# A change to a kernel

A Trainium2 kernel in raw Bass. Each change is traced through the code before it is run; then its result is given, and at the end why.

## The inputs

From the reference program:

~~~python
D_MODEL = 1024
BATCH = 1
SEQ = 256
DEPTH = 2
N_MEM = 256
CONV_WIDTH = D_MODEL
CONV_KERNEL = 31
DIFF_HEADS = 8
DIFF_HEAD_DIM = D_MODEL // DIFF_HEADS // 2
ATTN_WIDTH = DIFF_HEADS * 2 * DIFF_HEAD_DIM
IN_COLS = 2 * CONV_WIDTH + 3 * ATTN_WIDTH + 2 * D_MODEL
Q_BLOCK = 128
ROPE_THETA = 10000.0
X_HEADS = 4
X_HEAD_DIM = D_MODEL // X_HEADS
N_GROUPS = 4
EXPERTS_PER_GROUP = 8
N_EXPERTS = N_GROUPS * EXPERTS_PER_GROUP
TOP_K = 2
EXPERT_FF = D_MODEL // 2
MOE_BLOCK = 128
RMS_EPS = 1e-6
LN_EPS = 1e-5
kernel_name = 'hybrid_conformer_diffattn_hmoe_encoder'
_drawn_inputs = setup_inputs
def setup_inputs(seed: int = 0) -> dict:
    key = jax.random.key(seed)
    ks = iter(jax.random.split(key, 40))
    def w(shape, fan_in):
        return jax.random.normal(next(ks), shape, jnp.float32) * (fan_in ** -0.5)
    def gain(shape):
        return 1.0 + 0.02 * jax.random.normal(next(ks), shape, jnp.float32)
    def small(shape, s):
        return s * jax.random.normal(next(ks), shape, jnp.float32)
    L, D = DEPTH, D_MODEL
    return {
        'x': jax.random.normal(next(ks), (BATCH, SEQ, D), jnp.float32),
        'mem': jax.random.normal(next(ks), (BATCH, N_MEM, D), jnp.float32),
        'positions': jnp.broadcast_to(jnp.arange(SEQ, dtype=jnp.int32), (BATCH, SEQ)),
        'norm_mix_g': gain((L, D)),
        'w_in': w((L, D, IN_COLS), D),
        'conv_dw': w((L, CONV_KERNEL, CONV_WIDTH), CONV_KERNEL),
        'conv_db': small((L, CONV_WIDTH), 0.02),
        'conv_ln_g': gain((L, CONV_WIDTH)),
        'conv_ln_b': small((L, CONV_WIDTH), 0.02),
        'w_conv_out': w((L, CONV_WIDTH, D), CONV_WIDTH),
        'lam_q1': small((L, DIFF_HEAD_DIM), 0.1),
        'lam_k1': small((L, DIFF_HEAD_DIM), 0.1),
        'lam_q2': small((L, DIFF_HEAD_DIM), 0.1),
        'lam_k2': small((L, DIFF_HEAD_DIM), 0.1),
        'subln_g': gain((L, 2 * DIFF_HEAD_DIM)),
        'w_attn_out': w((L, ATTN_WIDTH, D), ATTN_WIDTH),
        'w_out': w((L, D, D), D),
        'norm_mem_g': gain((L, D)),
        'norm_x_g': gain((L, D)),
        'w_xq': w((L, D, D), D),
        'w_xkv': w((L, D, 2 * D), D),
        'w_xo': w((L, D, D), D),
        'norm_ffn_g': gain((L, D)),
        'w_group': w((L, D, N_GROUPS), D),
        'b_group': small((L, N_GROUPS), 0.01),
        'w_router': w((L, D, N_EXPERTS), D),
        'b_router': small((L, N_EXPERTS), 0.01),
        'w1': w((L, N_EXPERTS, D, EXPERT_FF), D),
        'w3': w((L, N_EXPERTS, D, EXPERT_FF), D),
        'w2': w((L, N_EXPERTS, EXPERT_FF, D), EXPERT_FF),
        'final_norm_g': gain((D,)),
    }
def setup_inputs(seed=0):
    import zlib
    import numpy as np
    out = dict(_drawn_inputs(seed))
    spreads = {}
    factors = {'norm_x_g': 5.616, 'b_group': 3.303, 'final_norm_g': 2.925}
    for name, (base, spread) in spreads.items():
        noise = np.random.default_rng([zlib.crc32(name.encode()), seed]).standard_normal(out[name].shape)
        drawn = base * np.exp(spread * noise) if base else spread * noise
        out[name] = __import__('jax').numpy.asarray(drawn.astype(out[name].dtype))
    for name, factor in factors.items():
        out[name] = (out[name] * factor).astype(out[name].dtype)
    return out
~~~

## The kernel

This version passes the check below. Parts that the changes do not touch are left out, as marked.

~~~python
import math
from contextlib import ExitStack
import numpy as np
import concourse.bass as bass
from concourse import mybir
P = 128
F32 = mybir.dt.float32
F32R = mybir.dt.float32r
I32 = mybir.dt.int32
ALU = mybir.AluOpType
ACT = mybir.ActivationFunctionType
AX = mybir.AxisListType
LAYERS = 2
T = 256
TT = T // P
D = 1024
DC = D // P
# ... lines 18 to 22 left out
GROUPS = 4
PER_GROUP = 8
EXPERTS = GROUPS * PER_GROUP
FF = D // 2
FC = FF // P
SLAB = 512
RING = 6
PAIRS = EXPERTS // 2
# ... lines 31 to 36 stand in the diff
K_WR = DC * ROWS
K_RB = K_WR + DC * NR
K_SUB = K_RB + NR
K_LAM = K_SUB + 1
K_XG = K_LAM + 1
NPK = K_XG + DC
C_ID = 0
C_TRI = C_ID + P
C_MEAN = C_TRI + P
C_IOTA = C_MEAN + P
C_THR = C_IOTA + CAP
C_DESC = C_THR + MAX_PASSES - 1
# ... lines 49 to 56 left out
PROD = 3 * TURNS // 2
C_FWD = C_OML + LAYERS
C_INV = C_FWD + 3 * 2 * PROD
C_TAPS = C_INV + 2 * P
NCON = C_TAPS + 2 * PROD
# ... lines 62 to 65 left out
SIN_MAX = 3.1415925
# ... lines 67 to 69 left out
EXTRA_SLOT = 9
FIRST_PAIRS = [(6, 7, 4, 8, 3, 2), (0, 1, 5, EXTRA_SLOT, 6, 7)]
PAIR_SLOTS = [(5, 6, 7, 4, 8, 2), (3, 0, 1, 5, 6, 7), (4, 8, 2, 3, 0, 1)]
KINDS = len(PAIR_SLOTS)
TRIPLES = PAIRS // KINDS
UP_HALF = 4
UPS = 2 * UP_HALF
PER_PAIR = UPS + 4
LAND = 2
QUARTERS = 4
SPLITS = 4
NQ = QUARTERS * len(SLABS)
BANKS = 8
# ... lines 83 to 98 left out
def banks_of_jobs():
    where, used, at = {}, [0] * BANKS, [-1] * BANKS
# ... lines 101 to 105 left out
        elif job in pairs("ct"):
            banks = (0, 2, 3, 4)
        elif job in ("v.2", "v.3") or job.startswith("gate"):
# ... lines 109 to 114 left out
        at[b] = n
# ... lines 116 to 118 left out
WHERE, USED = banks_of_jobs()
EARLY_IN = [sum(WHERE[j][0] == b for j in EARLY_JOBS) for b in range(BANKS)]
UNFREED = ("router0", "router1", "rank", "counts")
def last_quarters():
    at = {}
# ... lines 124 to 133 left out
def bank(job):
    return WHERE[job][0]
def turn(job):
    return WHERE[job][1]
class Chain:
    def __init__(self, eng, sem):
        self.eng, self.sem, self.n = eng, sem, 0
    def note(self, ins):
        ins.then_inc(self.sem, 1)
        self.n += 1
        return self.n
    def after(self, n):
        self.eng.wait_ge(self.sem, n)
    def link(self, ins):
        self.after(self.note(ins))
def constants():
# ... lines 150 to 164 left out
    for t in range(P):
        cos, sin = np.cos(angle * t) * 2 / PERIOD, np.sin(angle * t) * 2 / PERIOD
        back = np.concatenate([cos + sin, sin, -cos])
        c[0:PROD, C_INV + t] = back[0:PROD]
        c[0:PROD, C_INV + P + t] = back[PROD:]
        c[PROD, C_INV + t] = 1.0
# ... lines 171 to 177 stand in the diff
    c[:, C_INVF] = np.exp(step * (p % HALF).astype(np.float32) / np.float32(HALF))
    c[:, C_MLO] = (p // CAP) % 2 == 0
    c[:, C_MHI] = (p // CAP) % 2 == 1
# ... lines 181 to 184 left out
def encoder(nc, consts, x, mem, positions, norm_mix_g, w_in, conv_dw, conv_db, conv_ln_g, conv_ln_b, w_conv_out,
            lam_q1, lam_k1, lam_q2, lam_k2, subln_g, w_attn_out, w_out, norm_mem_g, norm_x_g, w_xq, w_xkv, w_xo,
            norm_ffn_g, w_group, b_group, w_router, b_router, w1, w3, w2, final_norm_g, out):
    with ExitStack() as ctx:
        def sb(name, shape, dt=F32):
            return ctx.enter_context(nc.sbuf_tensor(name, shape, dt))
        def sem(name):
            return ctx.enter_context(nc.semaphore(name))
        ring = sb("ring", [P, RING, DC * SLAB])
        ring_at = nc.sbuf_base - RING * DC * SLAB * 4
        h_u = sb("h_u", [P, 2, TT * D])
        h = h_u[:, 0, :].rearrange("p (s d) -> p s d", s=TT)
        uT = h_u[:, 1, :].rearrange("p (c t) -> p c t", c=DC)
        big = sb("big", [P, 7, DC * T])
# ... lines 199 to 208 stand in the diff
        sqo = sb("sqo", [P, ATTN_STEPS // 4, P])
        tail = sb("tail", [P, 2 * T + SLAB + FC * 2 * CAP])
        ps = ctx.enter_context(nc.psum_tensor("ps", [P, 8, SLAB], F32))
        quarter_bytes = 2 * DC * P * 4
        operand_bytes = DC * T * 4
        wsplit = nc.alloc_sbuf_tensor_at("weight_split", [P, SPLITS, 2, DC * P], F32R,
                                         offset=ring_at + LAND * DC * SLAB * 4).ap()
        xsplit = nc.alloc_sbuf_tensor_at("operand_split", [P, 4, DC, T], F32R,
                                         offset=ring_at + LAND * DC * SLAB * 4 + SPLITS * quarter_bytes).ap()
# ... lines 218 to 243 left out
        xqT = chunks(4)
        gate_a = chunks(5)
        o_all = big[:, 6, :].rearrange("p (s e) -> p s e", s=ATTN_STEPS)
# ... lines 247 to 254 stand in the diff
        rb = cur[:, K_RB:K_SUB]
        sub_col = cur[:, K_SUB:K_SUB + 1]
        neglam = cur[:, K_LAM:K_LAM + 1]
        expert_gain = cur[:, K_XG:NPK]
# ... lines 259 to 269 left out
        E = wk(0, 2, 2, T)
# ... lines 271 to 277 left out
        ss = small[:, 82:84]
# ... lines 279 to 289 left out
        roff = [0]
        def rt(*shape):
            n = int(np.prod(shape))
            a = rbuf[:, roff[0]:roff[0] + n]
            roff[0] += n
            if len(shape) == 1:
                return a
# ... lines 297 to 325 stand in the diff
        spread = rt(TT, 2, 2, CAP)
        xe = rt(DC, 2 * CAP)
        up_t = rt(FC, 2, CAP)
        y_sb = sqo[:].rearrange("p g e -> p (g e)")
        rbuf = tail
        roff[0] = 0
# ... lines 332 to 334 left out
        up_in = [sem(f"up_slabs_landed_kind_{t}") for t in range(KINDS)]
        down_in = [sem(f"down_slabs_landed_kind_{t}") for t in range(KINDS)]
        first_up_in = [sem(f"up_slabs_landed_pair_{n}") for n in range(2)]
        first_down_in, second_down_in = sem("down_slabs_landed_pair_0"), [sem(f"down_halves_{k}_landed_pair_1") for k in range(2)]
        last_up_in = [sem(f"last_up_halves_{k}_landed") for k in range(2)]
        last_down_in = [sem(f"last_down_halves_{k}_landed") for k in range(2)]
        mixer_done = sem("mixer_buffers_free")
        slab_in = [sem(f"dense_slab_landed_{i}") for i in range(LAND)]
        freed = sem("expert_slots_freed")
        ident_in, cst_in, x_in, par_in, pos_in, mem_in, lam_in, sub_in, router_in = (sem(n) for n in (
            "identity_in", "consts_in", "x_in", "params_in", "pos_in", "mem_in", "lambdas_in", "subln_in", "router_params_in"))
        st_rows, st_pk, st_mss, st_mvar, st_msq, st_mn, st_mt, st_mg = (sem("setup_" + n) for n in (
            "rows_turned", "rows_kept", "mem_squares", "mem_variance", "mem_root", "mem_normed", "mem_turned",
            "mem_kept"))
        st_ang, st_cs, st_dot, st_exp, st_ch = (sem("setup_" + n) for n in (
            "angles", "sincos", "lambda_dots", "lambda_exps", "vector_chain"))
# ... lines 351 to 356 stand in the diff
                "up_first_half", "up_done", "up_out", "up_turned", "silu_ready", "hidden_ready", "down_done", "down_out"))
        added = [sem(f"moe_added_{s}") for s in range(TT)]
        fin_g, fin_ss, fin_var, fin_sq, fin_ch, fin_out, out_done = (sem("final_" + n) for n in (
            "gain_in", "squares", "variance", "root", "chain", "rows_ready", "stored"))
        each = {}
        def layered(count, name):
            made = sem(name)
            each[made.num] = count
            return made
        unread = [sum(WHERE[j][0] == b for j in UNFREED) for b in range(BANKS)]
        full = [layered(USED[b], f"bank_full_{b}") for b in range(BANKS)]
        free = [layered(USED[b] - unread[b], f"bank_free_{b}") for b in range(BANKS)]
        dch, ach = sem("vector_chain"), sem("scalar_chain")
# ... lines 370 to 373 left out
        m_hi, xo_hi = (layered(4, n) for n in ("merged_high", "cross_high"))
        conv_hi_ready, conv_lo_ready = (layered(1, n) for n in ("conv_high_ready", "conv_low_ready"))
        n_ss, n_var, n_root, n_inv, n_ready, n_turned, n_ready_act = (layered(c, "norm_" + n) for c, n in (
            (4 * TT, "squares"), (3, "variance"), (3, "root"), (3, "root_inverse"), (2, "first_rows_ready"),
# ... lines 378 to 383 stand in the diff
        v_ready = layered(4, "v_ready")
        s_full, nm_ready, a_ready, at_full, at_ready = (layered(ATTN_STEPS, "attn_" + n) for n in (
            "scores", "max_ready", "mix_ready", "mix_turned", "mix_columns"))
        exp_ready = layered(2 * ATTN_STEPS, "attn_exp_ready")
# ... lines 388 to 393 left out
        h_ready = layered(8, "h_ready")
# ... lines 395 to 397 left out
        r_diff, r_exp, r_gap, r_gexp, r_mask, rank_ready = (layered(1, "router_" + n) for n in (
# ... lines 399 to 402 left out
        def slab_source(name, L):
            kind, half = name[:-1], int(name[-1])
# ... lines 405 to 441 left out
        def _(sp):
# ... lines 443 to 450 left out
            def up(L, i, j, at, landed):
                sp.dma_start(up_slot(at), up_source((w1, w3)[j % 2], L, 2 * i + j // 2)).then_inc(landed, 16)
            def up_half(L, i, j, at, k, landed):
                cs = slice(k * DC // 2, (k + 1) * DC // 2)
                sp.dma_start(up_slot(at)[:, cs, :],
                             up_source((w1, w3)[j % 2], L, 2 * i + j // 2)[:, cs, :]).then_inc(landed, 16)
# ... lines 457 to 461 left out
            def pair(L, i, kind, after_last=False):
                n = sp.snap(m)
                at = PAIR_SLOTS[kind]
                if after_last:
                    sp.wait_ge(freed, n * PER_PAIR + PER_PAIR + UPS)
                else:
                    sp.wait_ge(freed, n * PER_PAIR + UPS)
                up(L, i, 0, at[0], up_in[kind])
                if not after_last:
                    sp.wait_ge(freed, n * PER_PAIR + PER_PAIR)
                up(L, i, 1, at[1], up_in[kind])
                up(L, i, 2, at[2], up_in[kind])
                if not after_last:
                    sp.wait_ge(freed, n * PER_PAIR + PER_PAIR + UPS)
                up(L, i, 3, at[3], up_in[kind])
                if after_last:
                    sp.wait_ge(freed, n * PER_PAIR + 2 * PER_PAIR)
                for e in range(2):
                    down(L, i, e, at[4 + e], down_in[kind])
                sp.reg_add(m, m, 1)
            def third_pair(L, i):
                n = sp.snap(m)
                at = PAIR_SLOTS[i]
                sp.wait_ge(freed, n * PER_PAIR + UPS)
                up(L, i, 0, at[0], up_in[i])
                up(L, i, 1, at[1], up_in[i])
                sp.wait_ge(freed, n * PER_PAIR + PER_PAIR)
                up(L, i, 2, at[2], up_in[i])
                up(L, i, 3, at[3], up_in[i])
                sp.wait_ge(freed, n * PER_PAIR + PER_PAIR + UPS)
# ... lines 492 to 494 left out
            def last_pair(L):
                n, i = sp.snap(m), PAIRS - 1
                at = PAIR_SLOTS[0]
                sp.wait_ge(freed, n * PER_PAIR + PER_PAIR)
                for j in range(3):
                    up_half(L, i, j, at[j], 0, last_up_in[0])
                sp.wait_ge(freed, n * PER_PAIR + PER_PAIR + UP_HALF)
# ... lines 502 to 504 left out
                sp.wait_ge(freed, n * PER_PAIR + PER_PAIR + UPS)
# ... lines 506 to 510 left out
            def first_pairs(L, due):
                zero, one = FIRST_PAIRS
# ... lines 513 to 516 left out
                sp.wait_ge(*due(full[bank("px3")], turn("px3")))
                up(L, 0, 3, zero[3], first_up_in[0])
                sp.wait_ge(*due(w_lo, NQ))
                up(L, 1, 1, one[1], first_up_in[1])
                sp.wait_ge(*due(w_used, NQ - 2))
                down(L, 0, 0, zero[4], first_down_in)
# ... lines 523 to 531 stand in the diff
                    for e in range(2):
                        down_half(L, 1, e, one[4 + e], k, second_down_in[k])
                if L:
                    sp.reg_add(m, m, 2)
            for L in range(LAYERS):
                due = layer_counts(L)
                n_pair = sp.snap(m)
                for n, name in enumerate(SLABS):
                    if n < LAND:
                        if L:
                            sp.wait_ge(freed, n_pair * PER_PAIR + PER_PAIR)
# ... lines 543 to 547 left out
                    if L == 0 and n == 1:
                        sp.dma_start(cst[:, P:NCON], consts[:, P:NCON]).then_inc(cst_in, 16)
# ... lines 550 to 560 left out
                sp.sem_inc(np_seen, 1)
# ... lines 562 to 572 left out
            for s in range(TT):
                for half in range(HALVES):
                    cols = slice(half * SLAB, (half + 1) * SLAB)
                    sp.wait_ge(fin_out, HALVES * s + half + 1)
                    sp.dma_start(out[0, s * P:(s + 1) * P, cols], uN[:, s, cols]).then_inc(out_done, 16)
            sp.wait_ge(out_done, 16 * TT * HALVES)
# ... lines 579 to 626 left out
        def _(act):
# ... lines 628 to 655 left out
            for L in range(LAYERS):
# ... lines 657 to 691 left out
                def turned(kind, dst, row, j):
                        b = bank(f"{kind}{j}")
                        act.wait_ge(*due(full[b], turn(f"{kind}{j}")))
                        for c in range(2):
                            ins = act.activation(dst[:, 2 * j + c, :], ps[:, b, c * T:(c + 1) * T], ACT.Copy,
                                                 scale=par[:, 2 * j + c, row:row + 1])
                            if c == 0:
                                ins.then_inc(n_turned, 1)
                            else:
                                ins.then_inc(free[b], 1)
# ... lines 702 to 762 left out
                def silu_columns():
                    for j in range(4):
                        b = bank(f"ct{j}")
                        act.wait_ge(*due(full[b], turn(f"ct{j}")))
                        for c in range(2):
                            n = 2 * j + c
                            ins = act.activation(conv[:, n, :], ps[:, b, c * T:(c + 1) * T], ACT.Silu,
# ... lines 770 to 795 left out
                for s in range(ATTN_STEPS + 1):
                    if s < ATTN_STEPS:
# ... lines 798 to 801 left out
                        for c in range(2):
                            ins = act.activation(E[:, s % 2, c, :], ps[:, score_banks(s) + c, 0:T], ACT.Exp,
# ... lines 804 to 917 left out
            for s in range(TT):
                act.wait_ge(added[s], act.snap(u))
                act.activation(uT[:, s * FC:(s + 1) * FC, :].rearrange("p c t -> p (c t)"), h_sum(s), ACT.Square,
                               accum_out=ss[:, s:s + 1]).then_inc(fin_ss, 1)
                act.wait_ge(fin_var, s + 1)
                act.activation(ss[:, s:s + 1], ss[:, s:s + 1], ACT.Sqrt).then_inc(fin_sq, 1)
        @block.vector
        def _(dve):
            sc = Chain(dve, st_ch)
            dve.wait_ge(st_mss, TT)
            dve.tensor_scalar(mss, mss, 1.0 / D, RMS_EPS, ALU.mult, ALU.add).then_inc(st_mvar, 1)
# ... lines 929 to 931 left out
            for s in range(TT):
                dve.tensor_scalar(mem_diag[:, s, :], ident, mss[:, s:s + 1], None, ALU.mult).then_inc(st_mn, 1)
# ... lines 934 to 936 left out
            dve.sem_inc(st_pk, 1)
            def keep_mem(j):
                dve.wait_ge(st_mt, j + 1)
                dve.tensor_copy(memT[:, 2 * j:2 * j + 2, :],
                                ps[:, 2 + j, :].rearrange("p (c t) -> p c t", c=2)).then_inc(st_mg, 1)
# ... lines 942 to 947 stand in the diff
                sc.link(dve.tensor_scalar(ang, posf, cst[:, C_INVF:C_INVF + 1], None, ALU.mult))
                kk = wk(1536, 2, T)
                sc.link(dve.tensor_scalar(kk[:, 1, :], ang, 1.0 / (2 * math.pi), 0.0, ALU.mult, ALU.add))
                sc.link(dve.tensor_scalar(kk[:, 0, :], ang, 1.0 / (2 * math.pi), 0.25, ALU.mult, ALU.add))
# ... lines 952 to 958 left out
                ins = dve.tensor_scalar(red, red, SIN_MAX, -SIN_MAX, ALU.min, ALU.max)
                ins.then_inc(st_ang, 1)
            def lambda_dots():
# ... lines 962 to 966 left out
                dve.tensor_reduce(small[:, 104:108], lp, AX.X, ALU.add).then_inc(st_dot, 1)
# ... lines 968 to 981 left out
            for L in range(LAYERS):
                due = layer_counts(L)
                low_done = [0]
                def low_to(q):
                    for k in range(low_done[0], min(q, NQ)):
                        dve.wait_ge(*due(w_hi, k + 1))
                        dve.tensor_tensor(split_quarter(k, 1), landed_quarter(k), split_quarter(k, 0).bitcast(F32),
                                          ALU.subtract).then_inc(w_lo, 1)
# ... lines 990 to 1009 left out
                def turned(kind, dst, row, j):
                        job = f"{kind}{j}"
                        dve.wait_ge(*due(full[bank(job)], turn(job)))
                        dve.tensor_tensor(dst[:, 2 * j:2 * j + 2, :], both(job), bcast(job, 2 * j, row),
                                          ALU.mult).then_inc(free[bank(job)], 1)
                def low(job, dst, c, n, have, scale, ready):
                    hi, lo = (d[:, c:c + n, :] for d in dst)
                    at = c % 2
# ... lines 1018 to 1049 left out
                def gated(j):
                    job, s, half = f"a.{j}", j % 2, j // 2
# ... lines 1052 to 1192 left out
                def add_to_h(kind, base, jobs=range(4)):
                    for j in jobs:
                        job, s, half = f"{kind}{j}", j % 2, j // 2
                        low_ahead(job)
                        dve.wait_ge(*due(full[bank(job)], turn(job)))
                        hs = h[:, s, half * SLAB:(half + 1) * SLAB]
                        dve.tensor_tensor(hs, hs, ps[:, bank(job), :], ALU.add).then_inc(h_ready, 1)
                        dve.wait_ge(*due(h_ready, base + j + 1))
                        dve.sem_inc(free[bank(job)], 1)
                dve.wait_ge(*due(merged_ready, 4))
                dve.sem_inc(mixer_done, 1)
# ... lines 1204 to 1220 left out
                def px_out(hd):
                    job = f"px{hd}"
                    dve.wait_ge(*due(full[bank(job)], turn(job)))
# ... lines 1224 to 1226 left out
                    dve.tensor_tensor(lo, both(job), hi.bitcast(F32), ALU.subtract).then_inc(xo_ready, 1)
                    dve.wait_ge(*due(xo_ready, hd + 1))
                    dve.sem_inc(free[bank(job)], 1)
# ... lines 1230 to 1240 left out
                px_out(2)
                px_out(3)
                add_to_h("xo.", 4, (0, 1))
# ... lines 1244 to 1297 stand in the diff
                    if n is not None:
                        dve.wait_ge(xg_done, n)
                        dve.wait_ge(spread_ready, n * 2)
                    dve.tensor_tensor(sel, two(rank, i).unsqueeze(3).to_broadcast([P, TT, 2, CAP]),
                                      iota.unsqueeze(1).unsqueeze(1).to_broadcast([P, TT, 2, CAP]),
                                      ALU.is_equal).then_inc(sel_ready, 1)
# ... lines 1304 to 1311 left out
                def pair_tokens(n):
                    dve.wait_ge(xg_done, n + 1)
                    dve.tensor_tensor(xe, ps[:, 0, :].rearrange("p (c s) -> p c s", c=DC),
                                      expert_gain.unsqueeze(2).to_broadcast([P, DC, 2 * CAP]),
                                      ALU.mult).then_inc(xe_ready, 1)
# ... lines 1317 to 1325 left out
                def pair_two_on(i):
                    n = dve.snap(u)
                    pair_tail(n)
# ... lines 1329 to 1337 stand in the diff
                ch.link(dve.tensor_scalar(cnt1, cnt1, float(D), None, ALU.mult))
                ch.link(dve.tensor_tensor(thr7, cst[:, C_THR:C_THR + MAX_PASSES - 1],
                                          cnt1.to_broadcast([P, MAX_PASSES - 1]), ALU.is_lt))
                ch.link(dve.tensor_reduce(cnt1, thr7, AX.X, ALU.add))
                dve.tensor_scalar(npass_i[:], cnt1, 1.0, None, ALU.add).then_inc(rank_ready, 1)
                dve.wait_ge(*due(rank_ready, 1))
                dve.sem_inc(np_ready, 1)
# ... lines 1345 to 1351 stand in the diff
                pair_tail(dve.snap(u))
                pair_tail(dve.snap(u), more=False)
                passes = dve.value_load(npass_i[0:1, 0:1], min_val=1, max_val=MAX_PASSES)
# ... lines 1355 to 1361 stand in the diff
                        pair_ahead(dve.snap(u) + 1, 1)
                        with dve.Fori(0, PAIRS - 2) as i:
                            pair_two_on(i)
                        pair_tail(dve.snap(u))
# ... lines 1366 to 1371 left out
            for s in range(TT):
                dve.wait_ge(fin_ss, s + 1)
                dve.tensor_scalar(ss[:, s:s + 1], ss[:, s:s + 1], 1.0 / D, RMS_EPS, ALU.mult, ALU.add).then_inc(fin_var, 1)
# ... lines 1375 to 1381 left out
        def _(pe):
# ... lines 1383 to 1412 left out
            for L in range(LAYERS):
                due = layer_counts(L)
                def begin(job):
                    if turn(job) > 1:
                        pe.wait_ge(*due(free[bank(job)], turn(job) - 1))
                    return ps[:, bank(job), :]
# ... lines 1419 to 1496 left out
                def turn_norm(kind, src, jobs=range(4)):
                    for j in jobs:
                        job = f"{kind}{j}"
                        turn_rows(begin(job), src, j).then_inc(full[bank(job)], 1)
# ... lines 1501 to 1659 left out
                def xvalues(hd):
# ... lines 1661 to 1668 left out
                    last.then_inc(full[bank(f"px{hd}")], 1)
# ... lines 1670 to 1688 left out
                def route(ks):
                    for s in range(TT):
                        dst = begin(f"router{s}")
                        for k in ks:
                            if s == 0 and k % 2 == 0:
                                pe.wait_ge(*due(free[bank(f"nf{k // 2}")], turn(f"nf{k // 2}")))
                                if k % 4 == 2:
                                    pe.wait_ge(*due(n_turned, k // 4 + 1))
                            last = pe.matmul(dst[:, 0:NR], uT[:, k, s * P:(s + 1) * P], wr[:, k, :],
                                             start=(k == 0), stop=(k == DC - 1))
                        if ks[-1] == DC - 1:
                            last.then_inc(full[bank(f"router{s}")], 1)
                def route_first_half(c):
                    if c == 0:
                        pe.wait_ge(*due(h_ready, 6))
                        turn_norm("nf", h, (0, 1))
# ... lines 1705 to 1733 stand in the diff
                        for s in range(TT):
                            last = pe.matmul(ps[:, 0, c * 2 * CAP:(c + 1) * 2 * CAP], uN[:, s, c * P:(c + 1) * P],
# ... lines 1736 to 1741 stand in the diff
                        last = pe.transpose(ps[:, 2, s * P:(s + 1) * P],
                                            spread[:, s].rearrange("p e w s -> p (e w s)"), ident)
                    last.then_inc(gt_done, 1)
                def first_tokens():
                    n = pe.snap(u)
# ... lines 1747 to 1755 stand in the diff
                            e = j // 2
                            last = pe.matmul(ps[CAP * j:CAP * (j + 1), 1, :], xe[:, k, e * CAP:(e + 1) * CAP],
                                             up_slot(slots[j])[:, k, :], start=(k == 0), stop=(k == DC - 1),
# ... lines 1759 to 1765 stand in the diff
                    pe.wait_ge(up_done, n + 1)
                    pe.sem_inc(freed, UPS - UP_HALF)
# ... lines 1768 to 1773 left out
                def down_product(n, slots, landed):
                    pe.wait_ge(upt_ready, n + 1)
                    for f in range(FC):
                        if f % 2 == 0:
                            pe.wait_ge(*landed[f // 2])
                        for j in range(4):
                            e, half = j // 2, j % 2
# ... lines 1781 to 1785 left out
                    pe.sem_inc(freed, PER_PAIR - UPS)
                def scatter(n):
                    pe.wait_ge(y_out, n + 1)
                    for s in range(TT):
                        for half in range(HALVES):
                            last = pe.matmul(ps[:, 4 + 2 * s + half, :], scat[:, half, s * P:(s + 1) * P], y_sb,
# ... lines 1792 to 1800 stand in the diff
                    if more:
                        gather(n + 1, 1)
                    down_product(n, slots, downs)
                    if more:
                        turn_spread(n + 1)
                    scatter(n)
# ... lines 1807 to 1810 left out
                def last_pair():
                    c = pe.snap(ends)
                    pair(PAIR_SLOTS[0], [(last_up_in[k], c * 64 + 64) for k in range(2)],
                         [(last_down_in[k], c * 32 + 32) for k in range(2)], more=False)
# ... lines 1815 to 1823 stand in the diff
                        kind_pair(kind)
                pe.wait_ge(*due(rank_ready, 1))
                passes = pe.value_load(npass_i[0:1, 0:1], min_val=1, max_val=MAX_PASSES)
# ... lines 1827 to 1851 left out
~~~

## The check

Each version is built for the chip and then run in the instruction-level simulator with its race detector on. The run must end, and the outputs must be finite and agree with the reference within bounds. A version can fail by a data race, a semaphore race, a deadlock, NaN or inf, wrong values, a read of memory that it has not written, or a refusal by the build. The simulator fills memory that was never written with NaN and refuses most reads of bytes that still belong to an earlier tile.

## Change 1, to the kernel above

~~~diff
--- before.py
+++ after.py
@@ -31,6 +31,9 @@
 CAP = 32
 MAX_PASSES = T // CAP
 HALVES = D // SLAB
+TOP = 8
+BIG = 3e38
+HUGE = 1e38
 R_LNG, R_LNB, R_MIX, R_MEM, R_X, R_FFN = range(6)
 ROWS = 6
 NR = GROUPS + EXPERTS
@@ -171,7 +174,7 @@
     for k in range(KERN):
         re, im = np.cos(angle * k), -np.sin(angle * k)
         c[k, C_TAPS:C_TAPS + 2 * PROD] = np.concatenate([re, im - re, re + im])
-    c[:, C_IOTA:C_IOTA + CAP] = np.arange(CAP)
+    c[:, C_IOTA:C_IOTA + CAP] = (np.arange(CAP) + 1) / D
     c[:, C_THR:C_THR + MAX_PASSES - 1] = CAP * np.arange(1, MAX_PASSES)
     c[:, C_DESC:C_DESC + EXPERTS] = EXPERTS - np.arange(EXPERTS)
     step = np.float32(-math.log(10000.0))
@@ -199,10 +202,12 @@
         big_at = nc.sbuf_base - 7 * DC * T * 4
         memT = sb("memT", [P, DC, T])
         cst = sb("cst", [P, NCON])
+        cst_at = nc.sbuf_base - NCON * 4
         pk = sb("pk", [P, LAYERS, NPK])
         cur = sb("cur", [P, NPK])
         rope_cs = sb("rope_cs", [P, 2, T])
         work = sb("work", [P, 2304])
+        work_at = nc.sbuf_base - 2304 * 4
         small = sb("small", [P, 224])
         mem_diag = work[:, 2048 - TT * P:2048].rearrange("p (s t) -> p s t", s=TT)
         npass_i = sb("npass_i", [P, 1], I32)
@@ -247,8 +252,8 @@
         uN = rows(6)
         memN = rows(3)
         ident = cst[:, C_ID:C_ID + P]
-        tri = cst[:, C_TRI:C_TRI + P]
-        mean_m = cst[:, C_MEAN:C_MEAN + P]
+        rank_sums = nc.alloc_sbuf_tensor_at("rank_sums", [P, 2, P], F32R, offset=cst_at + C_TRI * 4).ap()
+        tri, mean_m = rank_sums[:, 0], rank_sums[:, 1]
         iota = cst[:, C_IOTA:C_IOTA + CAP]
         par = cur[:, 0:K_WR].rearrange("p (c r) -> p c r", c=DC)
         wr = cur[:, K_WR:K_RB].rearrange("p (c n) -> p c n", c=DC)
@@ -297,29 +302,27 @@
             names = "abcd"[:len(shape)]
             return a.rearrange(f"p ({' '.join(names)}) -> p {' '.join(names)}",
                                **{k: s for k, s in zip(names[:-1], shape[:-1])})
-        logit = rt(TT, NR)
-        m_g = rt(TT)
+        picked_r = nc.alloc_sbuf_tensor_at("picked", [P, TT, EXPERTS], F32R, offset=work_at).ap()
+        picked = rt(TT, EXPERTS)
+        logit = rt(TT, TOP - GROUPS + NR)
+        lg = logit[:, :, TOP - GROUPS:TOP]
+        best_g = rt(TT, TOP)
+        left_g = rt(TT, TOP)
         d_g = rt(TT, GROUPS)
         e_g = rt(TT, GROUPS)
         g_w = rt(TT)
-        eq_g = rt(TT, GROUPS)
-        oh_g = rt(TT, GROUPS)
-        mx_g = rt(TT)
+        off_g = rt(TT, GROUPS)
         masked = rt(TT, EXPERTS)
-        top1 = rt(TT)
-        top2 = rt(TT)
-        first = rt(TT, EXPERTS)
-        mx_e = rt(TT)
-        oh1 = rt(TT, EXPERTS)
-        oh2 = rt(TT, EXPERTS)
+        best_e = rt(TT, 4 * TOP)
+        top1, top2 = best_e[:, :, 0], best_e[:, :, 4]
+        left_e = rt(TT, EXPERTS)
         gap = rt(TT)
         e_gap = rt(TT)
         w_1 = rt(TT)
         w_2 = rt(TT)
         tok_w = rt(TT, EXPERTS)
-        tok_w2 = rt(TT, EXPERTS)
-        picked = rt(TT, EXPERTS)
         rank = rt(TT, EXPERTS)
+        assert roff[0] <= 1024
         rbuf = work[:, 1024:2304]
         roff[0] = 0
         sel = rt(TT, 2, CAP)
@@ -351,6 +354,7 @@
         taps_landed = sem("conv_taps_landed")
         row_taken, h_taken = sem("layer_first_rows_taken"), sem("layer_other_rows_taken")
         np_ready, np_seen = sem("passes_ready"), sem("passes_seen")
+        xg_half, xe_half = sem("first_gathered_half"), sem("first_tokens_half")
         sel_ready, spread_ready, xg_done, gt_done, xe_ready, scat_ready, up_half, up_done, up_out, upt_done, silu_ready, \
             upt_ready, y_done, y_out = (sem("moe_" + n) for n in (
                 "select_ready", "spread_ready", "gathered", "spread_turned", "tokens_ready", "scatter_ready",
@@ -378,6 +382,7 @@
             (2, "columns_ready"), (2 + TT, "other_rows_ready")))
         sig_ready, glu_ready, taps_ready, conv_y, ln_out = (layered(4, n) for n in (
             "glu_sigmoid_ready", "glu_ready", "conv_taps_transformed", "conv_rows_ready", "ln_silu_ready"))
+        n_first, h_kept = layered(1, "norm_first_column_ready"), layered(1, "h_kept_in_psum")
         ln_var, ln_root, ln_y = layered(1, "ln_variance"), layered(1, "ln_root"), layered(TT, "ln_scaled")
         qraw_ready, rope_ready = (layered(8, n) for n in ("rope_raw_ready", "rope_ready"))
         swap_in = [layered(4 * 4 * 16, f"rope_halves_swapped_{i}") for i in range(2)]
@@ -523,9 +528,11 @@
                 sp.wait_ge(*due(w_used, NQ))
                 down(L, 0, 1, zero[5], first_down_in)
                 up(L, 1, 2, one[2], first_up_in[1])
-                sp.wait_ge(*due(full[bank("rank")], turn("rank")))
+                sp.wait_ge(*due(full[bank("router1")], turn("router1")))
+                up_half(L, 1, 3, one[3], 1, first_up_in[1])
+                sp.wait_ge(*due(h_kept, 1))
                 sp.wait_ge(*due(n_ready_act, 2 + TT))
-                up(L, 1, 3, one[3], first_up_in[1])
+                up_half(L, 1, 3, one[3], 0, first_up_in[1])
                 n = sp.snap(m) + 2 if L else 0
                 for k in range(2):
                     sp.wait_ge(freed, n * PER_PAIR + (k + 1) * UP_HALF)
@@ -942,6 +949,7 @@
             def rope_angles():
                 dve.wait_ge(pos_in, 16)
                 dve.wait_ge(cst_in, 16)
+                sc.note(dve.tensor_copy(rank_sums, cst[:, C_TRI:C_TRI + 2 * P].rearrange("p (w n) -> p w n", w=2)))
                 posf = wk(256, T)
                 ang, turns, red = posf, wk(512, 2, T), wk(512, 2, T)
                 sc.link(dve.tensor_copy(posf, work[:, 0:T].bitcast(I32)))
@@ -1244,54 +1252,52 @@
                 low_ahead("xo.2")
                 turned("nf", uT, R_FFN, 0)
                 add_to_h("xo.", 4, (2, 3))
-                turned("nf", uT, R_FFN, 2)
+                b = bank("nf2")
+                dve.wait_ge(*due(full[b], turn("nf2")))
+                for c in range(2):
+                    k = DC // 2 + c
+                    ins = dve.tensor_scalar(uT[:, k, :], ps[:, b, c * T:(c + 1) * T], par[:, k, R_FFN:R_FFN + 1], None, ALU.mult)
+                    if c == 0:
+                        ins.then_inc(n_first, 1)
+                    else:
+                        ins.then_inc(free[b], 1)
                 variance(2)
                 inverse(2)
                 def over(a, n):
                     return a.unsqueeze(2).to_broadcast([P, TT, n])
-                def desc(n):
-                    return cst[:, C_DESC + EXPERTS - n:C_DESC + EXPERTS].unsqueeze(1).to_broadcast([P, TT, n])
+                ch.note(dve.memset(logit[:, :, 0:TOP - GROUPS], -BIG))
+                ch.note(dve.memset(best_g, BIG))
+                ch.link(dve.memset(best_e, BIG))
                 for s in range(TT):
                     dve.wait_ge(*due(full[bank(f"router{s}")], turn(f"router{s}")))
+                    n = ch.note(dve.scalar_tensor_tensor(logit[:, s, TOP - GROUPS:], ps[:, bank(f"router{s}"), 0:NR],
+                                                         ss[:, s:s + 1], rb, ALU.mult, ALU.add))
+                ch.after(n)
+                ch.link(dve.tensor_reduce(best_g[:, :, 0], lg, AX.X, ALU.max))
                 for s in range(TT):
-                    ch.link(dve.scalar_tensor_tensor(logit[:, s, :], ps[:, bank(f"router{s}"), 0:NR],
-                                                     ss[:, s:s + 1], rb, ALU.mult, ALU.add))
-                lg = logit[:, :, 0:GROUPS]
-                ch.link(dve.tensor_reduce(m_g, lg, AX.X, ALU.max))
-                dve.tensor_tensor(d_g, lg, over(m_g, GROUPS), ALU.subtract).then_inc(r_diff, 1)
-                ch.link(dve.tensor_tensor(eq_g, lg, over(m_g, GROUPS), ALU.is_equal))
-                ch.link(dve.tensor_tensor(eq_g, eq_g, desc(GROUPS), ALU.mult))
-                ch.link(dve.tensor_reduce(mx_g, eq_g, AX.X, ALU.max))
-                ch.link(dve.tensor_tensor(oh_g, eq_g, over(mx_g, GROUPS), ALU.is_equal))
-                ch.link(dve.tensor_scalar(oh_g, oh_g, -1.0, 1e30, ALU.add, ALU.mult))
+                    n = ch.note(dve.match_replace(left_g[:, s, :], best_g[:, s, :], logit[:, s, 0:TOP], BIG))
+                dve.tensor_tensor(d_g, lg, over(best_g[:, :, 0], GROUPS), ALU.subtract).then_inc(r_diff, 1)
+                ch.after(n)
+                ch.link(dve.tensor_scalar(off_g, left_g[:, :, TOP - GROUPS:], HUGE, -1e30, ALU.is_lt, ALU.mult))
+                ch.link(dve.tensor_tensor(masked.rearrange("p s (g e) -> p s g e", g=GROUPS),
+                                          logit[:, :, TOP:].rearrange("p s (g e) -> p s g e", g=GROUPS),
+                                          off_g.unsqueeze(3).to_broadcast([P, TT, GROUPS, PER_GROUP]), ALU.add))
                 for s in range(TT):
-                    ch.link(dve.tensor_tensor(masked[:, s, :].rearrange("p (g e) -> p g e", g=GROUPS),
-                                              logit[:, s, GROUPS:NR].rearrange("p (g e) -> p g e", g=GROUPS),
-                                              oh_g[:, s, :].unsqueeze(2).to_broadcast([P, GROUPS, PER_GROUP]), ALU.add))
-                for top, oh in ((top1, oh1), (top2, oh2)):
-                    ch.link(dve.tensor_reduce(top, masked, AX.X, ALU.max))
-                    ch.link(dve.tensor_tensor(first, masked, over(top, EXPERTS), ALU.is_equal))
-                    ch.link(dve.tensor_tensor(first, first, desc(EXPERTS), ALU.mult))
-                    ch.link(dve.tensor_reduce(mx_e, first, AX.X, ALU.max))
-                    ch.link(dve.tensor_tensor(oh, first, over(mx_e, EXPERTS), ALU.is_equal))
-                    if oh is oh1:
-                        ch.link(dve.scalar_tensor_tensor(masked, oh1, -3e30, masked, ALU.mult, ALU.add))
-                dve.tensor_tensor(picked, oh1, oh2, ALU.add).then_inc(r_mask, 1)
+                    n = ch.note(dve.max(best_e[:, s, ::4], masked[:, s, :]))
+                ch.after(n)
+                for s in range(TT):
+                    n = ch.note(dve.match_replace(left_e[:, s, :], best_e[:, s, 0:TOP], masked[:, s, :], BIG))
                 dve.tensor_tensor(gap, top2, top1, ALU.subtract).then_inc(r_gap, 1)
+                ch.after(n)
+                dve.tensor_scalar(picked_r, left_e, HUGE, None, ALU.is_ge).then_inc(r_mask, 1)
                 dve.wait_ge(*due(r_exp, 1))
                 ch.link(dve.tensor_reduce(g_w, e_g, AX.X, ALU.add))
                 ch.link(dve.reciprocal(g_w, g_w))
-                dve.wait_ge(*due(r_gexp, 1))
-                ch.link(dve.tensor_scalar(w_1, e_gap, 1.0, None, ALU.add))
-                ch.link(dve.reciprocal(w_1, w_1))
-                ch.link(dve.tensor_tensor(w_1, w_1, g_w, ALU.mult))
-                ch.link(dve.tensor_tensor(w_2, w_1, e_gap, ALU.mult))
                 rkb = ps[:, bank("rank"), :]
+                dve.wait_ge(*due(r_mask, 1))
                 dve.wait_ge(*due(full[bank("rank")], turn("rank")))
-                ch.link(dve.tensor_scalar(rank, rkb[:, 0:TT * EXPERTS].rearrange("p (s e) -> p s e", s=TT), float(D), 1.0,
-                                          ALU.mult, ALU.add))
-                ch.link(dve.tensor_tensor(rank, rank, picked, ALU.mult))
-                ch.link(dve.tensor_scalar(rank, rank, -1.0, None, ALU.add))
+                ch.link(dve.scalar_tensor_tensor(rank, rkb[:, 0:TT * EXPERTS].rearrange("p (s e) -> p s e", s=TT), 1.0 / D,
+                                                 picked, ALU.add, ALU.mult))
                 def two(tokens, i):
                     return tokens[:, :, 2 * i:2 * i + 2] if isinstance(i, int) else tokens[:, :, bass.ds(i * 2, 2)]
                 def pair_select(n, i):
@@ -1329,9 +1335,26 @@
                     pair_select(n + 2, i + 2)
                     pair_spread(n + 2, i + 2)
                 pair_select(None, 0)
-                ch.link(dve.tensor_tensor(tok_w, oh1, over(w_1, EXPERTS), ALU.mult))
-                ch.link(dve.tensor_tensor(tok_w2, oh2, over(w_2, EXPERTS), ALU.mult))
-                ch.link(dve.tensor_tensor(tok_w, tok_w, tok_w2, ALU.add))
+                dve.wait_ge(*due(r_gexp, 1))
+                ch.link(dve.tensor_scalar(w_1, e_gap, 1.0, None, ALU.add))
+                ch.link(dve.reciprocal(w_1, w_1))
+                ch.link(dve.tensor_tensor(w_1, w_1, g_w, ALU.mult))
+                ch.link(dve.tensor_tensor(w_2, w_1, e_gap, ALU.mult))
+                for s in range(TT):
+                    n = ch.note(dve.tensor_scalar(tok_w[:, s, :], masked[:, s, :], top1[:, s:s + 1], w_1[:, s:s + 1],
+                                                  ALU.is_equal, ALU.mult))
+                ch.after(n)
+                for s in range(TT):
+                    n = ch.note(dve.scalar_tensor_tensor(tok_w[:, s, :], tok_w[:, s, :], w_2[:, s:s + 1], picked[:, s, :],
+                                                         ALU.max, ALU.mult))
+                ch.after(n)
+                def token_half(part):
+                    cs = slice(part * DC // 2, (part + 1) * DC // 2)
+                    at = slice(part * DC * CAP, (part + 1) * DC * CAP)
+                    return dve.tensor_tensor(xe[:, cs, :], ps[:, 0, at].rearrange("p (c s) -> p c s", c=DC // 2),
+                                             expert_gain[:, cs].unsqueeze(2).to_broadcast([P, DC // 2, 2 * CAP]), ALU.mult)
+                dve.wait_ge(xg_half, L + 1)
+                token_half(0).then_inc(xe_half, 1)
                 dve.wait_ge(*due(full[bank("counts")], turn("counts")))
                 ch.link(dve.tensor_reduce(cnt1, ps[:, bank("counts"), 0:EXPERTS], AX.X, ALU.max))
                 pair_spread(dve.snap(u), 0, again=False)
@@ -1345,7 +1368,8 @@
                 def pair_ahead(n, i):
                     pair_select(n, i)
                     pair_spread(n, i)
-                pair_tokens(dve.snap(u))
+                dve.wait_ge(xg_done, dve.snap(u) + 1)
+                token_half(1).then_inc(xe_ready, 1)
                 pair_ahead(dve.snap(u) + 1, 1)
                 with dve.Fori(0, PAIRS - 2) as i:
                     pair_two_on(i)
@@ -1355,7 +1379,7 @@
                 with dve.If(passes > 1):
                     with dve.Fori(1, passes) as _p:
                         dve.drain()
-                        dve.tensor_scalar(rank, rank, -float(CAP), None, ALU.add)
+                        dve.tensor_scalar(rank, rank, -float(CAP) / D, None, ALU.add)
                         dve.drain()
                         pair_ahead(dve.snap(u), 0)
                         pair_tokens(dve.snap(u))
@@ -1705,29 +1729,50 @@
                     if c == 2:
                         pe.wait_ge(*due(cur_ready, 2))
                         route(range(DC // 2))
+                def keep_rows(s, half):
+                    return pe.matmul(ps[:, 4 + 2 * s + half, :], ident, h[:, s, half * SLAB:(half + 1) * SLAB],
+                                     start=True, stop=True)
+                def turn_last(s):
+                    pe.wait_ge(*due(h_ready, 7 + s))
+                    for j in (2, 3):
+                        dst = begin(f"nf{j}") if s == 0 else ps[:, bank(f"nf{j}"), :]
+                        for c in range(2):
+                            last = pe.transpose(dst[:, c * T + s * P:c * T + (s + 1) * P],
+                                                h[:, s, (2 * j + c) * P:(2 * j + c + 1) * P], ident)
+                        if s == TT - 1:
+                            last.then_inc(full[bank(f"nf{j}")], 1)
+                def route_last():
+                    dst = [ps[:, bank(f"router{s}"), :] for s in range(TT)]
+                    ready = ((n_first, 1), (n_turned, 2), (free[bank("nf2")], turn("nf2")), (free[bank("nf3")], turn("nf3")))
+                    for n, k in enumerate((4, 6, 5, 7)):
+                        pe.wait_ge(*due(*ready[n]))
+                        for s in range(TT):
+                            last = pe.matmul(dst[s][:, 0:NR], uT[:, k, s * P:(s + 1) * P], wr[:, k, :], start=False, stop=(n == 3))
+                            if n == 3:
+                                last.then_inc(full[bank(f"router{s}")], 1)
                 row_jobs("xo.", "xo1", (2, 3), xo_s, route_first_half)
+                turn_last(0)
                 settle()
-                pe.wait_ge(*due(h_ready, 8))
-                turn_norm("nf", h, (2, 3))
-                route(range(DC // 2, DC))
-                for s in range(TT):
-                    for half in range(HALVES):
-                        pe.matmul(ps[:, 4 + 2 * s + half, :], ident, h[:, s, half * SLAB:(half + 1) * SLAB],
-                                  start=True, stop=True)
+                keep_rows(0, 0)
+                turn_last(1)
+                keep_rows(0, 1)
+                route_last()
+                keep_rows(1, 0)
+                keep_rows(1, 1).then_inc(h_kept, 1)
                 def again(count, idle):
                     for _ in range(count):
                         pe.matmul(ps[:, idle, :], ident, cst[:, 0:SLAB], start=True, stop=True)
-                again(2, bank("nf3"))
+                again(1, bank("nf3"))
                 pe.wait_ge(*due(r_mask, 1))
                 dst = ps[:, bank("rank"), :]
-                pe.matmul(dst[:, 0:EXPERTS], tri, picked[:, 0, :], start=True, stop=True)
-                pe.matmul(dst[:, EXPERTS:2 * EXPERTS], tri, picked[:, 1, :], start=True, stop=False)
-                pe.matmul(dst[:, EXPERTS:2 * EXPERTS], mean_m, picked[:, 0, :], start=False,
+                pe.matmul(dst[:, 0:EXPERTS], tri, picked_r[:, 0, :], start=True, stop=True)
+                pe.matmul(dst[:, EXPERTS:2 * EXPERTS], tri, picked_r[:, 1, :], start=True, stop=False)
+                pe.matmul(dst[:, EXPERTS:2 * EXPERTS], mean_m, picked_r[:, 0, :], start=False,
                           stop=True).then_inc(full[bank("rank")], 1)
-                pe.matmul(ps[:, bank("counts"), 0:EXPERTS], mean_m, picked[:, 0, :], start=True, stop=False)
-                pe.matmul(ps[:, bank("counts"), 0:EXPERTS], mean_m, picked[:, 1, :], start=False,
+                pe.matmul(ps[:, bank("counts"), 0:EXPERTS], mean_m, picked_r[:, 0, :], start=True, stop=False)
+                pe.matmul(ps[:, bank("counts"), 0:EXPERTS], mean_m, picked_r[:, 1, :], start=False,
                           stop=True).then_inc(full[bank("counts")], 1)
-                def gather(n, part):
+                def gather(n, part, first=False):
                     if part == 0:
                         pe.wait_ge(sel_ready, n + 1)
                     for c in range(part * DC // 2, (part + 1) * DC // 2):
@@ -1736,6 +1781,8 @@
                                              sel[:, s].rearrange("p e s -> p (e s)"), start=(s == 0), stop=(s == TT - 1))
                     if part == 1:
                         last.then_inc(xg_done, 1)
+                    elif first:
+                        last.then_inc(xg_half, 1)
                 def turn_spread(n):
                     pe.wait_ge(spread_ready, n * 2 + 2)
                     for s in range(TT):
@@ -1747,9 +1794,17 @@
                     gather(n, 0)
                     gather(n, 1)
                     turn_spread(n)
-                def up_product(n, slots, landed):
-                    pe.wait_ge(xe_ready, n + 1)
+                def up_product(n, slots, landed, first=False):
+                    if first:
+                        pe.wait_ge(xe_half, L + 1)
+                    else:
+                        pe.wait_ge(xe_ready, n + 1)
                     for k in range(DC):
+                        if first and k == DC // 2:
+                            pe.wait_ge(up_half, n + 1)
+                            pe.sem_inc(freed, UP_HALF)
+                            gather(n, 1)
+                            pe.wait_ge(xe_ready, n + 1)
                         if k % (DC // 2) == 0:
                             pe.wait_ge(*landed[k // (DC // 2)])
                         for j in range(4):
@@ -1759,7 +1814,7 @@
                                              skip_group_check=True)
                         if k == DC // 2 - 1:
                             last.then_inc(up_half, 1)
-                        if k == DC // 2:
+                        if k == DC // 2 and not first:
                             pe.wait_ge(up_half, n + 1)
                             pe.sem_inc(freed, UP_HALF)
                     last.then_inc(up_done, 1)
@@ -1792,9 +1847,13 @@
                                              start=False, stop=True, skip_group_check=True)
                         last.then_inc(added[s], 1)
                     pe.reg_add(u, u, 1)
-                def pair(slots, ups, downs, more=True):
+                def pair(slots, ups, downs, more=True, first=False):
                     n = pe.snap(u)
-                    up_product(n, slots, ups)
+                    if first:
+                        gather(n, 0, first)
+                    up_product(n, slots, ups, first)
+                    if first:
+                        turn_spread(n)
                     if more:
                         gather(n + 1, 0)
                     turn_up(n)
@@ -1815,9 +1874,8 @@
                     pe.reg_add(ends, ends, 1)
                 again(1, bank("router1"))
                 pe.wait_ge(*due(n_ready_act, 4))
-                first_tokens()
-                pair(FIRST_PAIRS[0], [(first_up_in[0], L * 64 + 64)] * 2, [(first_down_in, L * 32 + 32)] * 2)
-                pair(FIRST_PAIRS[1], [(first_up_in[1], L * 64 + 64)] * 2, [(second_down_in[k], L * 32 + 32) for k in range(2)])
+                pair(FIRST_PAIRS[0], [(first_up_in[0], L * 64 + 64)] * 2, [(first_down_in, L * 32 + 32)] * 2, first=True)
+                pair(FIRST_PAIRS[1], [(first_up_in[1], L * 80 + 80)] * 2, [(second_down_in[k], L * 32 + 32) for k in range(2)])
                 kind_pair(2)
                 with pe.Fori(1, TRIPLES) as _i:
                     for kind in range(KINDS):
~~~

### Trace

1. Hunks in order.
- Constants `TOP`, `BIG`, `HUGE`; iota becomes `(arange+1)/D`.
- `cst_at`, `work_at`; `rank_sums`, an F32R alias over `cst` columns `C_TRI..C_TRI+2P`; `picked_r`, an F32R alias over `work[:, 0:64]`, which `picked` also names.
- Router buffers relaid in `work[:, 0:1024]`.
- New semaphores `xg_half`, `xe_half`, `n_first`, `h_kept`.
- SP: `up(L,1,3)` split into two halves on `first_up_in[1]`.
- DVE: copy into `rank_sums`; nf2 evacuated per column; top-k by `max` and `match_replace`; rank in units of 1/D; weights; `token_half(0)` and `token_half(1)` reading PSUM bank 0.
- PE: `keep_rows`, `turn_last`, `route_last`; rank matmuls on F32R; first pair with a split gather; wait `L*80+80`.

2. Router space. picked 64, logit 2×40=80, best_g 16, left_g 16, d_g 8, e_g 8, g_w 2, off_g 8, masked 64, best_e 64, left_e 64, four of 2, tok_w 64, rank 64: 530 floats. The assert allows 1024.

3. `first_up_in[1]`. Before: four slabs at 16 each = 64. Now three slabs plus two halves = 80 per layer. PE waits 80 at L=0 and 160 at L=1, the full count each time. Why slot 7's halves wait on router1 and `h_kept` depends on the slot map, which is left out.

4. Who writes `rank_sums` under its own name? `dve.tensor_copy(rank_sums, cst[...])` after `wait_ge(cst_in, 16)`. Source and destination are the same bytes exactly, not a partial overlap. The next `sc.link` waits for count 2, counted from the start of `rope_angles`, which covers the noted copy. PE reads it only after `r_mask`, which DVE raises much later. Values 0 and 1/1024 are powers of two or zero. The construction of tri is left out; the old `rank*D+1` implies that scale.

5. `picked_r` and `picked`. DVE writes `picked_r` with `.then_inc(r_mask, 1)`. PE waits `due(r_mask, 1)` before its matmuls. DVE now also waits `due(r_mask, 1)` before reading `picked`. Both readers are ordered. Whether the simulator accepts a read under the second name, the Trainium skill does not say.

6. Top-k values. `best_g` is BIG except index 0, the group maximum. `match_replace` marks one position BIG; `is_lt HUGE` times −1e30 masks the other three groups. `best_e[:, s, ::4]` takes 8 of 32 elements, so `best_e[:, s, 0:8]` holds top1 at 0, top2 at 4, and BIG elsewhere. Two positions of `left_e` become BIG, and `picked` is their indicator. For `tok_w`, `e_gap = exp(top2 − top1) ≤ 1` gives `w_2 ≤ w_1`, so `max(tok_w, w_2) * picked` yields w_1 and w_2 in the right places. Each producer group on `ch` ends in `ch.after(n)` or `ch.link`; `picked_r` has `r_mask` instead.

7. Rank scale. A token with r earlier picks gets (r+1)/1024 and matches iota slot r. An unpicked token gets 0; iota runs from 1/1024 to 32/1024, so there is no match. After one pass subtracts 32/1024, r=32 gives 1/1024, slot 0, and unpicked values go negative. All values are exact in fp32.

8. `route_last` waits. k=4 needs `n_first`, raised by DVE column c=0 of nf2. k=5 needs `free[nf2]`, raised by c=1. k=6 needs `n_turned` 2 and k=7 needs `free[nf3]`, both from ACT's `turned`. `free[nf2]` still gets one increment, and `full[nf2]` and `full[nf3]` one each in `turn_last(1)`. The bank numbers of the nf and router jobs against `keep_rows` banks 4 to 7 are left out.

9. First pair, PE side, L=0, n=0. `gather(0,0,True)` waits `sel_ready` 1 and writes `ps[:, 0, c*64:(c+1)*64]` for c=0..3, columns 0 to 255 of bank 0, then raises `xg_half` to 1. `up_product` waits `xe_half` 1 and runs k=0..3 into bank 1. At k=4 it waits `up_half` 1, adds 4 to `freed`, and calls `gather(n, 1)`, writing columns 256 to 511 of bank 0.

10. Does DVE read bank 0 while PE writes it? `token_half(0)` reads columns 0 to 255 after `wait_ge(xg_half, L + 1)` and raises `xe_half` on completion. PE issues `gather(n,1)` only after `wait_ge(xe_half, L + 1)`, so that read has ended. `token_half(1)` waits `xg_done` n+1, raised by the last matmul of `gather(n,1)`. PE then waits `xe_ready` n+1 before k=4 and before `gather(n+1, 0)` overwrites columns 0 to 255. The Trainium skill, "PSUM — Partial Sum Buffer", states that two engines collide on one bank and quadrant even at different columns; here both reads sit between semaphores on either side. The `start` flag of `gather(n,1)` clears bits over bank 0 but leaves data, and part 0 is already consumed.

11. Deadlock in that interleave? Between the two halves DVE waits `full[counts]`, issued by PE before the gather, then `pair_spread(..., again=False)`, whose body is left out, then `rank_ready`, its own. PE needs only `xe_half`, slabs and `up_half` to reach `gather(n,1)`. `turn_spread(0)` waits `spread_ready` 2, raised before `token_half(1)`. `pair_ahead(1,1)` first runs `pair_select`, which waits `xg_done` 1 and `spread_ready` 2, both met; its `pair_spread` has a body that is left out. No cycle appears in the printed lines. Counts per pair are unchanged: `freed` 4+4+4=12, `xg_done`, `xe_ready`, `gt_done` one each; `xg_half` and `xe_half` reach 1 at L=0 and 2 at L=1.

12. Extra passes. If they reuse `pair` with `first=False` after `first_tokens`, the wait on `xe_ready` from `pair_tokens` applies as before; those PE lines are left out.

13. Removed waits. `wait h_ready 8` becomes 7 then 8 in `turn_last`. `keep_rows(0,*)` reads `h[:,0]`, complete at count 7 (job 2 is s=0, half 1). `keep_rows(1,*)` follows the wait for 8. The wait on `r_gexp` moved with the `w_1` lines. `again(1, bank("nf3"))` follows the wait on `free[nf3]` in `route_last`. `xe` is written by `token_half(0)` after `xg_half`, raised by a matmul behind all earlier up matmuls; the Trainium skill, "TensorE: Matmul & The Clock Gate", states matmuls finish in program order.

14. Weighing. No printed line gives a certain fault. The open risks are the F32R aliases read under a second name, the strided output of `max`, and the unseen bank map for `keep_rows`. The riskiest new access is `gather(n, 1)` into bank 0 next to `token_half(0)`, closed by `pe.wait_ge(xe_half, L + 1)`. The forecast is a pass.

Verdict before the run: it passes the check (chance of passing: 62 in 100).

### Result

The version read memory that it had not written, or went out of bounds.

~~~text
RuntimeError: Attempt to read data for sbuf tensor cst (id: 10) accessed memory that's potentially conflicting with
  - rank_sums_53 (line 255, 
~~~

## Trying a fix

The message names a read through `cst` of bytes that conflict with `rank_sums`, the tensor allocated at line 255. It is cut before it gives the reading line. `rank_sums` covers columns 128 to 383 of `cst`, and change 1's `tensor_copy` in `rope_angles` writes them under the new name. Later `again` reads `cst[:, 0:SLAB]`, columns 0 to 511, which include all of them; this is likely the read that stopped. The repair must keep such reads off the renamed columns. Columns from `C_IOTA` hold loaded constants, need no extra space, and leave the F32R operands alone. The same slip stands at `picked`: DVE writes `picked_r`, then reads those bytes through `work` for `rank` and `tok_w`. That view has to come from `picked_r`.

~~~diff
--- before.py
+++ after.py
@@ -304,5 +304,6 @@
                                **{k: s for k, s in zip(names[:-1], shape[:-1])})
         picked_r = nc.alloc_sbuf_tensor_at("picked", [P, TT, EXPERTS], F32R, offset=work_at).ap()
-        picked = rt(TT, EXPERTS)
+        rt(TT, EXPERTS)
+        picked = picked_r.bitcast(F32)
         logit = rt(TT, TOP - GROUPS + NR)
         lg = logit[:, :, TOP - GROUPS:TOP]
@@ -1762,5 +1763,5 @@
                 def again(count, idle):
                     for _ in range(count):
-                        pe.matmul(ps[:, idle, :], ident, cst[:, 0:SLAB], start=True, stop=True)
+                        pe.matmul(ps[:, idle, :], ident, cst[:, C_IOTA:C_IOTA + SLAB], start=True, stop=True)
                 again(1, bank("nf3"))
                 pe.wait_ge(*due(r_mask, 1))
~~~

`again` now reads columns 384 to 895, past `rank_sums` and filled by the same load as before. Both readings of `picked` now use the name that was written, and the bare `rt` call keeps the layout at 530 floats. No semaphore count changes. The main risks are a left-out line, perhaps in `settle`, that also reads the renamed columns through `cst`, and the unseen bank map behind `keep_rows`. A pass is somewhat more likely than not. Chance of passing: 64 in 100.

The patched version passed the check.

The run confirms the pair of edits (not run on a chip): the refused read is gone, no sum in use changes, and all of change 1 stays. The edit to `picked` was not tested alone. The use of columns up to 895 rests on the left-out `TURNS`. "The repair must keep such reads off the renamed columns" is too strong: separate storage for `rank_sums` would also separate the bytes. Likewise "has to come from `picked_r`": a second write would serve.

## Why change 1 failed

The rule that decides comes from the stated check: most reads through one tensor of bytes that another tensor now holds are refused, even where the bytes hold valid data. Before the change, `tri` and `mean_m` were slices of `cst`, so the filler matmul's wide read met only its own tensor.

For this reader the code shows no harm on a chip: the bytes are initialised, and `again` writes banks whose results are no longer needed (the bank map is left out). The patch therefore mends no wrong result: it gives the filler matmul another operand and `picked` another name for the same bytes, so that the check accepts the reads.

The trace in hindsight. Step 4 went wrong. It asked "Who writes `rank_sums` under its own name?", noted "Source and destination are the same bytes exactly", and closed on PE's reads of `tri` and `mean_m`. It did not ask who reads those columns as `cst` afterwards. Its "PE reads it only after `r_mask`" is false of those bytes: `again(1, bank("nf3"))` reads them before `pe.wait_ge(*due(r_mask, 1))`. Step 13 visited that call but looked only at its PSUM bank, not at its moving operand.

Step 5 met the same pattern with `picked` and left it open, although the stated check refuses most reads of bytes that belong to another tile. The patched version does not keep that read. Step 14 listed the aliases as an open risk yet ranked `gather(n, 1)` above them. Its "No printed line gives a certain fault" passed over the alias, the copy and the read in `again`, all of them printed.

Step 3 names the wrong slot: `one[3]` is `EXTRA_SLOT`, which is 9, not slot 7, and the slot lists `FIRST_PAIRS` and `PAIR_SLOTS` are printed. This has no part in the failure. Step 4's "count 2" counts only from the start of `rope_angles`: earlier uses of `sc`, in part in omitted lines, make it 5. The sums 530, 80, 160 and 12 recount correctly.

To carry over. When a change lays a tensor over part of another with `alloc_sbuf_tensor_at` and writes through the new name, convert the alias to a column range. Then check every later read of the old name against that range, filler matmuls included.
